# A change to a kernel

A Trainium2 kernel in Tile. Each change is traced through the code before it is run; then its result is given, and at the end why.

## The inputs

From the reference program:

~~~python
D_MODEL = 1024
BATCH = 1
SEQ = 2048
DEPTH = 2
CHUNK = 64
HEAD_DIM = 64
D_MIX = D_MODEL
A_WIDTH = D_MIX // 4
R_WIDTH = 3 * D_MIX // 8
F_WIDTH = 3 * D_MIX // 8
A_GROUPS = A_WIDTH // HEAD_DIM
R_HEADS = R_WIDTH // HEAD_DIM
F_HEADS = F_WIDTH // HEAD_DIM
A_BLOCK = 128
Q_BLOCK = 128
ROPE_THETA = 10000.0
EPS = 1e-6
A_COLS = 3 * A_WIDTH
R_COLS = 4 * R_WIDTH
F_COLS = 4 * F_WIDTH + F_HEADS
D_IN = A_COLS + R_COLS + F_COLS
kernel_name = "hybrid_gmlp_retention_fox_block"
_drawn_inputs = setup_inputs
def setup_inputs(seed: int = 0) -> dict:
    key = jax.random.key(seed)
    ks = jax.random.split(key, 9)
    f32 = jnp.float32
    x = jax.random.normal(ks[0], (BATCH, SEQ, D_MODEL), f32)
    pre_gain = 1.0 + 0.02 * jax.random.normal(ks[1], (DEPTH, D_MODEL), f32)
    post_gain = 1.0 + 0.02 * jax.random.normal(ks[2], (DEPTH, D_MODEL), f32)
    w_in = jax.random.normal(ks[3], (DEPTH, D_MODEL, D_IN), f32) * (D_MODEL ** -0.5)
    b_forget = 3.0 + 0.5 * jax.random.normal(ks[4], (DEPTH, F_HEADS), f32)
    a_norm_gain = 1.0 + 0.02 * jax.random.normal(ks[5], (DEPTH, A_GROUPS, HEAD_DIM), f32)
    a_spatial_w = jax.random.normal(ks[6], (DEPTH, A_GROUPS, A_BLOCK, A_BLOCK), f32) * (A_BLOCK ** -0.5)
    a_spatial_b = 1.0 + 0.02 * jax.random.normal(ks[7], (DEPTH, A_GROUPS, A_BLOCK), f32)
    w_out = jax.random.normal(ks[8], (DEPTH, D_MIX, D_MODEL), f32) * (D_MIX ** -0.5)
    return {"x": x, "pre_gain": pre_gain, "post_gain": post_gain, "w_in": w_in,
            "b_forget": b_forget, "a_norm_gain": a_norm_gain, "a_spatial_w": a_spatial_w,
            "a_spatial_b": a_spatial_b, "w_out": w_out}
def setup_inputs(seed=0):
    import zlib
    import numpy as np
    out = dict(_drawn_inputs(seed))
    spreads = {}
    factors = {}
    for name, (base, spread) in spreads.items():
        noise = np.random.default_rng([zlib.crc32(name.encode()), seed]).standard_normal(out[name].shape)
        drawn = base * np.exp(spread * noise) if base else spread * noise
        out[name] = __import__('jax').numpy.asarray(drawn.astype(out[name].dtype))
    for name, factor in factors.items():
        out[name] = (out[name] * factor).astype(out[name].dtype)
    return out
~~~

## The kernel

This version passes the check below.

~~~python
from contextlib import ExitStack
import numpy as np
import concourse.bass as bass
import concourse.tile as tile
from concourse import mybir
from concourse._compat import with_exitstack
from concourse.masks import make_identity
F32 = mybir.dt.float32
F32R = mybir.dt.float32r
AF = mybir.ActivationFunctionType
ALU = mybir.AluOpType
AX = mybir.AxisListType
PSUM = bass.MemoryType.PSUM
DRAM = bass.MemoryType.DRAM
P = 128
SEQ = 2048
DM = 1024
NT = SEQ // P
KT = DM // P
HD = 64
NSB = 4
EPS = 1e-6
BIG = 1e30
NU = 27
LEAD = 20
PRE = 14
TLEAD = 3
POOL_EVERY = 4
NS = 2
class Background:
    def __init__(self):
        self.active = []
    def add(self, gen):
        try:
            next(gen)
            self.active.append(gen)
        except StopIteration:
            pass
    def tick(self):
        for gen in list(self.active):
            try:
                next(gen)
            except StopIteration:
                self.active.remove(gen)
    def drain(self):
        while self.active:
            self.tick()
def wait(n):
    for _ in range(n):
        yield
@with_exitstack
def trunk(ctx, tc, a, out):
    nc = tc.nc
    mm = nc.tensor.matmul
    depth = a["w_in"].shape[0]
    const = ctx.enter_context(tc.tile_pool(name="const", bufs=1))
    dram = ctx.enter_context(tc.tile_pool(name="dram", bufs=1, space=DRAM))
    ps = ctx.enter_context(tc.tile_pool(name="ps", bufs=1, space=PSUM))
    big = ctx.enter_context(tc.tile_pool(name="big", bufs=4))
    tp = ctx.enter_context(tc.tile_pool(name="tp", bufs=2))
    up = ctx.enter_context(tc.tile_pool(name="up", bufs=NU))
    ctx.enter_context(tc.manual_schedule())
    bg = Background()
    def U(name, dt=F32):
        return up.tile([P, 1024], dt, name=name, tag="u")
    BANKS = {"S": (512, NS), "B": (512, 6 - NS), "D": (512, 2)}
    def bank(name, tag):
        n, bufs = BANKS[tag]
        return ps.tile([P, n], F32, name=name, tag=tag, bufs=bufs)
    def big_tile(name, dt=F32):
        return big.tile([P, KT, 512], dt, name=name, tag="big")
    def small(name, shape, bufs=4):
        return tp.tile(shape, F32, name=name, tag=name, bufs=bufs)
    def heads(ap):
        return ap.rearrange("p (h d) -> p h d", d=HD)
    ident = const.tile([P, P], F32, name="ident")
    make_identity(nc, ident)
    mhalf = const.tile([P, 2], F32, name="mhalf")
    nc.vector.memset(mhalf, -0.5)
    def load_const(name, shape, src):
        t = const.tile(shape, F32, name=name)
        nc.sync.dma_start(out=t, in_=src)
        return t
    def bcast(src, n, tag):
        t = const.tile([P, n], F32, name=tag, tag=tag)
        nc.sync.dma_start(out=t, in_=src.partition_broadcast(P))
        return t
    def load_gain(src):
        t = U("gain")
        nc.sync.dma_start(out=t, in_=src.partition_broadcast(P))
        return t
    def load_x(src):
        x = U("x")
        nc.sync.dma_start(out=x, in_=src)
        return x
    def rstd_of(pieces, junk):
        ss = small("ss", [P, 2])
        rs = small("rs", [P, 1])
        for i, (ap, c) in enumerate(pieces):
            nc.scalar.activation(out=junk[:, c], in_=ap, func=AF.Square, accum_out=ss[:, i:i + 1])
        sm = ss[:, 0:1]
        if len(pieces) == 2:
            nc.gpsimd.tensor_tensor(out=rs, in0=ss[:, 0:1], in1=ss[:, 1:2], op=ALU.add)
            sm = rs
        nc.gpsimd.tensor_scalar(out=rs, in0=sm, scalar1=1.0 / DM, scalar2=EPS, op0=ALU.mult, op1=ALU.add)
        nc.gpsimd.tensor_tensor(out=rs, in0=rs, in1=mhalf[:, 0:1], op=ALU.pow)
        return rs
    def norm(x, gain, hT, t, lag, tag):
        h = U("h")
        rs = rstd_of([(x, slice(0, DM))], h)
        nc.vector.scalar_tensor_tensor(out=h, in0=x, scalar=rs, in1=gain, op0=ALU.mult, op1=ALU.mult)
        yield from wait(lag)
        for g in range(2):
            pt = bank("pt", tag)
            for k in range(4):
                kk = 4 * g + k
                nc.tensor.transpose(pt[:, k * P:(k + 1) * P], h[:, kk * P:(kk + 1) * P], ident)
            nc.scalar.copy(out=hT[t // 4][:, 4 * g:4 * g + 4, (t % 4) * P:(t % 4 + 1) * P],
                           in_=pt.rearrange("p (k c) -> p k c", c=P))
            if g == 0:
                yield
    def split(src, on_pool=False):
        t = U("HL", F32R)
        n = 1
        for d in src.shape[1:]:
            n *= d
        H, L = t[:, 0:n], t[:, 512:512 + n]
        v = (lambda ap: ap) if len(src.shape) == 2 else (lambda ap: ap.rearrange("p (k c) -> p k c", c=src.shape[2]))
        nc.scalar.copy(out=v(H), in_=src)
        eng = nc.gpsimd if on_pool else nc.vector
        eng.tensor_tensor(out=v(L), in0=src, in1=v(H), op=ALU.subtract)
        return H, L
    def weight_gen(pieces, dst, pool=lambda k: True):
        pend = []
        for k in range(KT + 2):
            if k < KT:
                if k % 2 == 0:
                    f2 = U("wf")
                f = f2[:, (k % 2) * 512:(k % 2 + 1) * 512]
                off = 0
                for src, w in pieces:
                    ap = src[k]
                    o_ = f[:, off:off + w]
                    if len(ap.shape) == 3:
                        o_ = o_.rearrange("p (c e) -> p c e", c=ap.shape[1])
                    nc.sync.dma_start(out=o_, in_=ap)
                    off += w
                pend.append(f[:, :off])
            if k > 1:
                dst.append(split(pend[k - 2], on_pool=pool(k)))
            yield
    def in_proj(l, hT, w0, next_norm):
        w_in = a["w_in"][l].rearrange("(k p) e -> k p e", p=P)
        rz = w_in[:, :, 768:2304].rearrange("k p (c e) -> k p c e", c=4)
        az = w_in[:, :, 0:768].rearrange("k p (c e) -> k p c e", c=3)
        chunks = [("v", [(w_in[:, :, 3072:3456], 384), (w_in[:, :, 3840:3846], 6)]),
                  ("g", [(w_in[:, :, 3456:3840], 384)]),
                  ("q", [(w_in[:, :, 2304:2688], 384)]), ("k", [(w_in[:, :, 2688:3072], 384)])]
        chunks += [(("a", m), [(az[:, :, :, m * P:(m + 1) * P], 384)]) for m in range(2)]
        chunks += [(("r", m), [(rz[:, :, :, m * P:(m + 1) * P], 512)]) for m in range(3)]
        W = [w0] + [[] for _ in chunks[1:]]
        qk = [[dram.tile([2, 2, HD, SEQ], F32, name=f"qk{l}{w}{m}") for m in range(3)] for w in range(2)]
        vscr = dram.tile([SEQ, 6, P], F32, name=f"vscr{l}")
        cscr = dram.tile([6, SEQ], F32, name=f"cscr{l}")
        gscr = [dram.tile([512, 384], F32, name=f"gscr{l}{s}") for s in range(NSB)]
        y = [dram.tile([512, DM], F32, name=f"y{l}{s}") for s in range(NSB)]
        lg = const.tile([P, 6, NT], F32, name="lg", tag="lg")
        bf = bcast(a["b_forget"][l], 6, "bf")
        qbds = tp.tile([P, 2, 2, P], F32, name="qbds", tag="qbds", bufs=1)
        nc.gpsimd.memset(qbds, 0.0)
        def qk_post(which, m, b, z):
            zt = U("zHL", F32R)
            zH, zL = zt[:, 0:512], zt[:, 512:1024]
            if which == 0:
                nc.scalar.activation(out=zH, in_=z, func=AF.Copy, scale=-0.125)
                nc.vector.scalar_tensor_tensor(out=zL, in0=z, scalar=-0.125, in1=zH, op0=ALU.mult, op1=ALU.subtract)
            else:
                nc.scalar.copy(out=zH, in_=z)
                nc.vector.tensor_tensor(out=zL, in0=z, in1=zH, op=ALU.subtract)
            for e in range(2):
                for i, zz in enumerate((zH, zL)):
                    nc.sync.dma_start(out=qk[which][m][e, i, :, b * 512:(b + 1) * 512],
                                      in_=zz[e * HD:(e + 1) * HD, :].bitcast(F32))
        def qk_chunks(hs):
            for which in range(2):
                ci = 2 + which
                for b in range(4):
                    nxt = []
                    wg = None
                    for m in range(3):
                        z = bank("z", "D")
                        c = slice(m * P, (m + 1) * P)
                        if m == 0 and b == 3:
                            wg = weight_gen(chunks[ci + 1][1], W[ci + 1], lambda k: k % 3 > 0)
                            next(wg)
                            next(wg)
                        for k in range(KT):
                            wH, wL = W[ci][k]
                            H, L = hs[k]
                            mm(z, lhsT=wH[:, c], rhs=H, start=(k == 0), stop=False)
                            mm(z, lhsT=wH[:, c], rhs=L, start=False, stop=False)
                            mm(z, lhsT=wL[:, c], rhs=H, start=False, stop=(k == KT - 1))
                            if m == 2 and (which, b) != (1, 3):
                                nxt.append(split(hT[(b + 1) % 4][:, k]))
                            elif m == 2 and k == 4:
                                nxt = token_split(0)
                            if wg and (m == 2 or (k % 4 == 3 and len(W[ci + 1]) < 4)):
                                next(wg, None)
                            bg.tick()
                        qk_post(which, m, b, z)
                    hs = nxt
            return hs
        def v_post(t, z):
            vv = tp.tile([P, 6, 2, HD], F32R, name="vv", tag="w3", bufs=3)
            zv = heads(z[:, 0:384])
            nc.scalar.copy(out=vv[:, :, 0], in_=zv)
            nc.vector.tensor_tensor(out=vv[:, :, 1], in0=zv, in1=vv[:, :, 0], op=ALU.subtract)
            nc.vector.tensor_tensor(out=lg[:, :, t], in0=z[:, 384:390], in1=bf, op=ALU.add)
            nc.sync.dma_start(out=vscr[t * P:(t + 1) * P].rearrange("p h d -> p (h d)"),
                              in_=vv.rearrange("p h i d -> p (h i d)").bitcast(F32))
            if t == NT - 1:
                yield from cum_forget()
            yield
        def cum_forget():
            lgf = lg.rearrange("p h t -> p (h t)")
            e1 = tp.tile([P, 96], F32, name="e1", tag="at")
            nc.scalar.activation(out=e1, in_=lgf, func=AF.Abs)
            nc.scalar.activation(out=e1, in_=e1, func=AF.Exp, scale=-1.0)
            nc.scalar.activation(out=e1, in_=e1, func=AF.Ln, bias=1.0)
            nc.vector.scalar_tensor_tensor(out=lgf, in0=lgf, scalar=0.0, in1=e1, op0=ALU.min, op1=ALU.subtract)
            yield from wait(16)
            pt = bank("ct", "B")
            nc.tensor.transpose(pt[:96, :P], lgf, ident)
            lt = tp.tile([96, P], F32, name="lt", tag="at")
            nc.scalar.copy(out=lt, in_=pt[:96, :P])
            cs = tp.tile([96, P], F32, name="cs", tag="kT")
            nc.vector.tensor_tensor_scan(out=cs, data0=lt, data1=lt, initial=0.0, op0=ALU.add, op1=ALU.bypass)
            yield from wait(4)
            pt = bank("ct2", "B")
            mm(pt[:96, 0:1], lhsT=tri, rhs=cs[:, P - 1:P])
            off = small("off", [96, 1], bufs=1)
            nc.scalar.copy(out=off, in_=pt[:96, 0:1])
            nc.vector.tensor_scalar(out=cs, in0=cs, scalar1=off, scalar2=None, op0=ALU.add)
            nc.sync.dma_start(out=cscr.rearrange("h (t p) -> (h t) p", p=P), in_=cs)
        def g_post(t, z):
            th = tp.tile([P, 384], F32, name="th", tag="w3", bufs=3)
            nc.scalar.activation(out=th, in_=z[:, :384], func=AF.Tanh, scale=0.5)
            nc.vector.scalar_tensor_tensor(out=th, in0=th, scalar=1.0, in1=z[:, :384],
                                           op0=ALU.add, op1=ALU.mult)
            nc.sync.dma_start(out=gscr[t // 4][(t % 4) * P:(t % 4 + 1) * P, :], in_=th)
            yield
        state = {}
        def r_post(m, t, z):
            if t == 0:
                state["s"] = tp.tile([P, P], F32, name="sbd", tag="sbd")
                nc.gpsimd.memset(state["s"], 0.0)
            sbd = state["s"]
            zc = z[:, 0:256].rearrange("p (c d) -> p c d", d=32)
            w3 = tp.tile([P, 4, 256], F32, name="w3", tag="w3", bufs=3)
            t1, t2, rot = w3[:, 0], w3[:, 1], w3[:, 2]
            half = lambda ap, i: ap.rearrange("p (c s d) -> p c s d", s=2, d=32)[:, :, i]
            bc = lambda tab, n: tab[:, t].unsqueeze(1).to_broadcast([P, n, 32])
            nc.vector.tensor_tensor(out=t1.rearrange("p (c d) -> p c d", d=32), in0=zc, in1=bc(cos, 8), op=ALU.mult)
            nc.vector.tensor_tensor(out=t2.rearrange("p (c d) -> p c d", d=32), in0=zc, in1=bc(sin, 8), op=ALU.mult)
            nc.gpsimd.tensor_tensor(out=half(rot, 0), in0=half(t1, 0), in1=half(t2, 1), op=ALU.subtract)
            nc.gpsimd.tensor_tensor(out=half(rot, 1), in0=half(t1, 1), in1=half(t2, 0), op=ALU.add)
            v = tp.tile([P, P], F32, name="v", tag="v")
            nc.scalar.copy(out=v, in_=z[:, 256:384])
            th = tp.tile([P, P], F32, name="rth", tag="rth")
            nc.scalar.activation(out=th, in_=z[:, 384:512], func=AF.Tanh, scale=0.5)
            g = tp.tile([P, P], F32, name="rg", tag="rg")
            nc.vector.scalar_tensor_tensor(out=g, in0=th, scalar=1.0, in1=z[:, 384:512], op0=ALU.add, op1=ALU.mult)
            kd = tp.tile([P, P], F32, name="kd", tag="kd")
            nc.gpsimd.tensor_tensor(out=heads(kd), in0=heads(rot[:, 128:256]),
                                    in1=kdec[:, 2 * m:2 * m + 2].unsqueeze(2).to_broadcast([P, 2, HD]), op=ALU.mult)
            yield from wait(4)
            pt = bank("pt", "B")
            nc.tensor.transpose(pt[:, 0:P], rot[:, 0:P], ident)
            nc.tensor.transpose(pt[:, P:2 * P], rot[:, P:2 * P], ident)
            kT = tp.tile([P, P], F32, name="kT", tag="kT")
            nc.scalar.copy(out=kT, in_=pt[:, P:2 * P])
            qbd = qbds[:, t % 2]
            nc.scalar.copy(out=qbd[0:HD, 0], in_=pt[0:HD, 0:P])
            nc.scalar.copy(out=qbd[HD:P, 1], in_=pt[HD:P, 0:P])
            qd = tp.tile([P, P], F32, name="qd", tag="qd")
            nc.vector.tensor_tensor(out=qd, in0=pt[:, 0:P], in1=qdec[:, m], op=ALU.mult)
            yield from wait(2)
            sc = bank("sc", "B")
            mm(sc[:, 0:256], lhsT=kT, rhs=qbd.rearrange("p h i -> p (h i)"))
            kv = sc[:, 256:384]
            if t < NT - 1:
                mm(kv, lhsT=kd, rhs=v)
            at = tp.tile([P, 2, P], F32, name="at", tag="at")
            nc.vector.tensor_tensor(out=at, in0=sc[:, 0:256].rearrange("p (h i) -> p h i", i=P),
                                    in1=dmat[:, 2 * m:2 * m + 2], op=ALU.mult)
            o = bank("o", "B")
            mm(o[:, 0:P], lhsT=qd, rhs=sbd, start=True, stop=False)
            yield from wait(2)
            mm(o[:, 0:HD], lhsT=at[:, 0], rhs=v[:, 0:HD], start=False, stop=False)
            mm(o[:, HD:P], lhsT=at[:, 1], rhs=v[:, HD:P], start=False, stop=True)
            if t < NT - 1:
                for e in range(2):
                    r = slice(e * HD, (e + 1) * HD)
                    nc.vector.scalar_tensor_tensor(out=sbd[r, r], in0=sbd[r, r], scalar=sdec[r, m:m + 1],
                                                   in1=kv[r, r], op0=ALU.mult, op1=ALU.add)
            yield
            mv = small("mv", [P, 2, 2])
            for e in range(2):
                bs = small("bs", [P, 6])
                nc.vector.bn_stats(out=bs, in_=o[:, e * HD:(e + 1) * HD])
                nc.vector.bn_aggr(out=mv[:, e], in_=bs)
            hr = small("hr", [P, 2])
            nc.gpsimd.tensor_scalar(out=hr, in0=mv[:, :, 1], scalar1=4.0, scalar2=4.0 * EPS, op0=ALU.mult, op1=ALU.add)
            nc.gpsimd.tensor_tensor(out=hr, in0=hr, in1=mhalf, op=ALU.pow)
            yield from wait(4)
            yr = tp.tile([P, P], F32, name="yr", tag="yr")
            for e in range(2):
                c = slice(e * HD, (e + 1) * HD)
                nc.vector.tensor_scalar(out=yr[:, c], in0=o[:, c], scalar1=mv[:, e, 0:1], scalar2=hr[:, e:e + 1],
                                        op0=ALU.subtract, op1=ALU.mult)
            nc.gpsimd.tensor_tensor(out=yr, in0=yr, in1=g, op=ALU.mult)
            yield
            nc.sync.dma_start(out=y[t // 4][(t % 4) * P:(t % 4 + 1) * P, 256 + m * P:256 + (m + 1) * P], in_=yr)
        def a_setup():
            ws = U("ws")
            wsT = ws[:, 0:512].rearrange("p (g i) -> p g i", g=4)
            ag = ws[:, 512:768]
            wsl = tp.tile([P, 512], F32, name="wsl", tag="w3", bufs=3)
            nc.sync.dma_start(out=wsl.rearrange("p (g j) -> p g j", g=4), in_=a["a_spatial_w"][l].rearrange("g i j -> i g j"))
            bs2 = const.tile([P, 4], F32, name="bs2", tag="bs2")
            nc.sync.dma_start(out=bs2, in_=a["a_spatial_b"][l].rearrange("g i -> i g"))
            nc.sync.dma_start(out=ag, in_=a["a_norm_gain"][l].rearrange("g d -> (g d)").partition_broadcast(P))
            state["ag"] = ag
            state["ws"] = wsT, bs2
            yield from wait(8)
            pt = bank("pt", "B")
            for gi in range(4):
                c = slice(gi * P, (gi + 1) * P)
                nc.tensor.transpose(pt[:, c], wsl[:, c], ident)
            nc.scalar.activation(out=ws[:, 0:512], in_=pt, func=AF.Copy, scale=0.5)
            for gi in range(4):
                nc.gpsimd.memset(wsT[64:128, gi, 0:64], 0.0)
            nc.gpsimd.tensor_scalar(out=bs2, in0=bs2, scalar1=0.5, scalar2=None, op0=ALU.mult)
        def a_post(m, t, z):
            s, r = divmod(t, 4)
            if r == 0:
                state["vu"] = U("vu")
            vn, ug = (state["vu"][:, i * 512:(i + 1) * 512].rearrange("p (e r d) -> p e r d", e=2, r=4) for i in range(2))
            uv = tp.tile([P, 256], F32, name="uv", tag="at")
            nc.scalar.activation(out=uv, in_=z[:, 0:256], func=AF.Gelu_apprx_tanh)
            th = tp.tile([P, P], F32, name="rth", tag="rth")
            nc.scalar.activation(out=th, in_=z[:, 256:384], func=AF.Tanh, scale=0.5)
            g = tp.tile([P, P], F32, name="rg", tag="rg")
            nc.vector.scalar_tensor_tensor(out=g, in0=th, scalar=1.0, in1=z[:, 256:384], op0=ALU.add, op1=ALU.mult)
            nc.gpsimd.tensor_tensor(out=ug[:, :, r], in0=heads(uv[:, 0:P]), in1=heads(g), op=ALU.mult)
            mv = small("mv", [P, 2, 2])
            for e in range(2):
                bs = small("bs", [P, 6])
                nc.vector.bn_stats(out=bs, in_=uv[:, P + e * HD:P + (e + 1) * HD])
                nc.vector.bn_aggr(out=mv[:, e], in_=bs)
            hr = small("hr", [P, 2])
            nc.gpsimd.tensor_scalar(out=hr, in0=mv[:, :, 1], scalar1=EPS, scalar2=None, op0=ALU.add)
            nc.gpsimd.tensor_tensor(out=hr, in0=hr, in1=mhalf, op=ALU.pow)
            yield from wait(3)
            for e in range(2):
                nc.vector.tensor_scalar(out=vn[:, e, r], in0=uv[:, P + e * HD:P + (e + 1) * HD],
                                        scalar1=mv[:, e, 0:1], scalar2=hr[:, e:e + 1],
                                        op0=ALU.subtract, op1=ALU.mult)
            nc.gpsimd.tensor_tensor(out=vn[:, :, r], in0=vn[:, :, r], in1=heads(state["ag"][:, m * P:(m + 1) * P]), op=ALU.mult)
            if r < 3:
                return
            yield from wait(3)
            wsT, bs2 = state["ws"]
            sc = bank("sc", "B")
            for e in range(2):
                mm(sc[:, e * 256:(e + 1) * 256], lhsT=wsT[:, 2 * m + e], rhs=vn[:, e].rearrange("p r d -> p (r d)"))
            yield
            ya = tp.tile([P, 512], F32, name="ya", tag="w3", bufs=3)
            for e in range(2):
                nc.vector.scalar_tensor_tensor(
                    out=ya.rearrange("p (r e d) -> p r e d", r=4, e=2)[:, :, e],
                    in0=sc[:, e * 256:(e + 1) * 256].rearrange("p (r d) -> p r d", d=HD),
                    scalar=bs2[:, 2 * m + e:2 * m + e + 1], in1=ug[:, e], op0=ALU.add, op1=ALU.mult)
            nc.sync.dma_start(out=y[s][:, m * P:(m + 1) * P].rearrange("(r p) c -> p r c", p=P),
                              in_=ya.rearrange("p (r c) -> p r c", r=4))
        def token_split(t):
            return [split(hT[t // 4][:, 4 * g:4 * g + 4, (t % 4) * P:(t % 4 + 1) * P]) for g in range(2)]
        loads = FoxLoads(l, qk, vscr, cscr)
        fx = None
        cur = token_split(0)
        for ci in (0, 1, 4, 5, 6, 7, 8):
            kind, pieces = chunks[ci]
            n = sum(w for _, w in pieces)
            wg = weight_gen(chunks[ci + 1][1], W[ci + 1]) if ci + 1 < len(chunks) else None
            last = ci == len(chunks) - 1
            if ci == 4:
                cur = qk_chunks(cur)
            if kind == ("a", 0):
                bg.add(a_setup())
            for t in range(NT):
                if wg and t >= 3:
                    next(wg, None)
                nxt = []
                z = bank("z", "D")
                if ci == 0 and next_norm:
                    next_norm(t)
                for k in range(KT):
                    H, L = cur[k // 4]
                    wH, wL = W[ci][k]
                    c = slice((k % 4) * P, (k % 4 + 1) * P)
                    mm(z[:, :n], lhsT=H[:, c], rhs=wH[:, :n], start=(k == 0), stop=False)
                    mm(z[:, :n], lhsT=H[:, c], rhs=wL[:, :n], start=False, stop=False)
                    mm(z[:, :n], lhsT=L[:, c], rhs=wH[:, :n], start=False, stop=(k == KT - 1))
                    if ci == 1 and t == NT - 1:
                        nxt.append(split(hT[0][:, k]))
                    elif k == 0 and not (last and t == NT - 1):
                        nxt = token_split((t + 1) % NT)
                    bg.tick()
                    if fx and k % 2 and fx.chunks < PRE and t >= 10:
                        fx.s_step()
                        loads.issue()
                        fx.e_step()
                cur = nxt
                if kind == "v":
                    bg.add(v_post(t, z))
                elif kind == "g":
                    bg.add(g_post(t, z))
                elif kind[0] == "r":
                    bg.add(r_post(kind[1], t, z))
                else:
                    bg.add(a_post(kind[1], t, z))
                if last:
                    if t == 3:
                        loads.kv(0)
                        loads.issue(2)
                    if t == 7:
                        loads.q(0)
                        loads.q(1)
                        loads.c(0)
                        loads.issue(4)
                        fx = Fox(loads, gscr, y)
                    if t == 8:
                        loads.kv(1)
                        loads.issue(2)
        bg.drain()
        return fx, y
    class FoxLoads:
        def __init__(self, l, qk, vscr, cscr):
            self.qk, self.vscr, self.cscr = qk, vscr, cscr
            self.K, self.V, self.Q, self.C = {}, {}, {}, {}
            self.queue = []
        def kv(self, h):
            if h >= 6:
                return
            m, e = divmod(h, 2)
            t = big_tile("kv", F32R)
            K = t[:, 0:4].rearrange("p c n -> p (c n)")
            V = t[:, 4:8].rearrange("p c (b d) -> p (c b) d", d=P)
            self.queue.append((K, self.qk[1][m][e].rearrange("i d t -> (i d) t")))
            self.queue.append((V, self.vscr[:, h].rearrange("(t p) d -> p t d", p=P)))
            self.K[h], self.V[h] = K, V
        def q(self, u):
            if u >= 6 * NSB:
                return
            h, s = divmod(u, NSB)
            m, e = divmod(h, 2)
            t = U("q", F32R).rearrange("p (i n) -> p i n", i=2)
            for d in range(2):
                self.queue.append((t[d * HD:(d + 1) * HD], self.qk[0][m][e, :, :, s * 512:(s + 1) * 512].rearrange("i d n -> d i n")))
            self.Q[u] = t[:, 0], t[:, 1]
        def issue(self, n=1):
            for _ in range(min(n, len(self.queue))):
                o, i = self.queue.pop(0)
                nc.gpsimd.dma_start(out=o, in_=i)
        def c(self, h):
            if h >= 6:
                return
            self.C[h] = []
            for b in range(2):
                t = U("cbc")
                nc.sync.dma_start(out=t, in_=self.cscr[h, b * 1024:(b + 1) * 1024].partition_broadcast(P))
                self.C[h].append(t)
    class Fox:
        def __init__(self, loads, gscr, y):
            self.ld, self.gscr, self.y = loads, gscr, y
            self.S = [(h, s, r, c) for h in range(6) for s in range(NSB) for r in range(4) for c in range(s + 1)]
            self.V = [(h, s, j) for h in range(6) for s in range(NSB) for j in range(4 * s + 4)]
            self.si = 0
            self.chunks = 0
            self.cols = 0
            self.vcols = 0
            self.vi = 0
            self.ti = 0
            self.rows = {}
            self.exps = []
            self.den = {}
            self.rd = {}
            self.T = {}
            self.o2 = {}
            self.low = None
            self.cbds = {}
            self.diag = [(h, s, r) for h in range(6) for s in range(NSB) for r in range(4)]
        def cbd_step(self):
            if not self.diag:
                return
            h, s, r = self.diag.pop(0)
            n = (r + 1) * P
            cbd = tp.tile([P, 512], F32, name="cbd", tag="w3", bufs=3)
            nc.gpsimd.affine_select(out=cbd[:, :n], in_=self.ld.C[h][s // 2][:, (s % 2) * 512:(s % 2) * 512 + n],
                                    pattern=[[-1, n]], compare_op=ALU.is_ge, fill=BIG, base=r * P, channel_multiplier=1)
            self.cbds[h, s, r] = cbd
        def s_step(self):
            if self.si >= len(self.S):
                return
            h, s, r, c = self.S[self.si]
            self.si += 1
            self.chunks += 1
            self.cols += 512 if c < s else (r + 1) * P
            if (r, c) == (0, 0):
                self.ld.issue(len(self.ld.queue))
                self.ld.q(4 * h + s + 2)
                if s == 3:
                    self.wide = [big_tile("rows") for _ in range(2)]
            K, Q = self.ld.K[h], self.ld.Q[4 * h + s]
            n = 512 if c < s else (r + 1) * P
            qc = slice(r * P, (r + 1) * P)
            if c == 0:
                if r == 0:
                    self.den[h, s] = small("den", [P, 4, 2], bufs=6)
                self.prev = 3e38
                if (h, s, r) not in self.cbds:
                    self.cbd_step()
            S = bank("S", "S")
            kc = slice(c * 512, c * 512 + n)
            mm(S[:, :n], lhsT=Q[0][:, qc], rhs=K[:, kc], start=True, stop=False)
            mm(S[:, :n], lhsT=Q[1][:, qc], rhs=K[:, kc], start=False, stop=True)
            if c % 2 == 0 and c < s:
                if s == 3:
                    self.tile = self.wide[r // 2][:, 4 * (r % 2) + c:4 * (r % 2) + c + 2].rearrange("p a n -> p (a n)")
                else:
                    self.tile = U("row")
                row = self.tile[:, 0:512]
            elif c % 2:
                row = self.tile[:, 512:1024]
            elif r % 2 == 0:
                self.shared = U("row")
                row = self.shared[:, 0:512]
            else:
                row = self.shared[:, 512:1024]
            cb = self.cbds.pop((h, s, r)) if c == s else self.ld.C[h][c // 2][:, (c % 2) * 512:(c % 2 + 1) * 512]
            mn = small("mn", [P, 1], bufs=12)
            nc.vector.tensor_tensor_reduce(out=row[:, :n], in0=S[:, :n], in1=cb[:, :n],
                                           scale=1.0, scalar=self.prev, op0=ALU.add, op1=ALU.min, accum_out=mn)
            self.prev = mn
            self.rows[h, s, r, c] = row
            if c % 2:
                self.exps.append([self.tile[:, :512 + n], None, self.den[h, s][:, r, c // 2:c // 2 + 1]])
            elif c == s:
                self.exps.append([row[:, :n], None, self.den[h, s][:, r, c // 2:c // 2 + 1]])
            if c == s:
                for e in self.exps:
                    e[1] = e[1] or mn
                self.cbd_step()
        def e_step(self):
            if self.exps and self.exps[0][1] is not None:
                row, mn, den = self.exps.pop(0)
                nc.scalar.activation(out=row, in_=row, func=AF.Exp, scale=-1.0, bias=mn, accum_out=den)
        def t_step(self):
            if self.ti >= len(self.V):
                return
            h, s, j = self.V[self.ti]
            r0 = max(0, j - 4 * s)
            c0 = r0 * P
            T = bank("T", "B")
            for r in range(r0, 4):
                nc.tensor.transpose(T[:, r * P:(r + 1) * P], self.rows[h, s, r, j // 4][:, (j % 4) * P:(j % 4 + 1) * P], ident)
            t = U("PHL", F32R)
            PH, PL = t[:, 0:512], t[:, 512:1024]
            if POOL_EVERY and self.ti % POOL_EVERY == POOL_EVERY - 1:
                Ts = U("Ts")
                nc.scalar.copy(out=Ts[:, c0:512], in_=T[:, c0:])
                nc.gpsimd.tensor_scalar(out=PH[:, c0:], in0=Ts[:, c0:512], scalar1=1.0, scalar2=0.0, op0=ALU.mult, op1=ALU.add)
                nc.gpsimd.tensor_tensor(out=PL[:, c0:], in0=Ts[:, c0:512], in1=PH[:, c0:], op=ALU.subtract)
                self.T[self.ti] = PH, PL
                self.ti += 1
                return
            nc.scalar.copy(out=PH[:, c0:], in_=T[:, c0:])
            self.low = lambda: nc.vector.tensor_tensor(out=PL[:, c0:], in0=T[:, c0:], in1=PH[:, c0:], op=ALU.subtract)
            self.T[self.ti] = PH, PL
            self.ti += 1
        def l_step(self):
            if self.low:
                self.low()
            self.low = None
        def v_step(self):
            h, s, j = self.V[self.vi]
            m, e = divmod(h, 2)
            PH, PL = self.T.pop(self.vi)
            c0 = max(0, j - 4 * s) * P
            if j == 0:
                self.acc = bank("acc", "D")
            V = self.ld.V[h]
            mm(self.acc[:, c0:], lhsT=V[:, j], rhs=PH[:, c0:], start=(j == 0), stop=False)
            mm(self.acc[:, c0:], lhsT=V[:, j], rhs=PL[:, c0:], start=False, stop=(j == 4 * s + 3))
            self.vi += 1
            if j == 4 * s + 3:
                bg.add(self.finish(h, s, self.acc))
        def finish(self, h, s, acc):
            m, e = divmod(h, 2)
            if e == 0 and s % 2 == 0:
                self.o2[s // 2] = U("o2")
            o2 = self.o2[s // 2][:, (s % 2) * 512:(s % 2 + 1) * 512]
            yield
            lo = tp.tile([HD, 512], F32, name="lo", tag="w3", bufs=3)
            nc.scalar.copy(out=lo, in_=acc[HD:P, :])
            nc.vector.tensor_tensor(out=o2[e * HD:(e + 1) * HD], in0=acc[0:HD, :], in1=lo, op=ALU.add)
            if e == 0:
                self.rd[s] = small("rd", [P, 2, 4], bufs=6)
            rd = self.rd[s]
            den = self.den.pop((h, s))
            nc.vector.tensor_reduce(out=rd[:, e], in_=den[:, :, 0:s // 2 + 1], op=ALU.add, axis=AX.X)
            if e == 0:
                return
            nc.gpsimd.tensor_scalar(out=rd, in0=rd, scalar1=2.0, scalar2=None, op0=ALU.mult)
            gy = U("gy")
            g, yf = gy[:, 0:512], gy[:, 512:1024]
            nc.sync.dma_start(out=g.rearrange("p (r c) -> p r c", c=P),
                              in_=self.gscr[s][:, m * P:(m + 1) * P].rearrange("(r p) c -> p r c", p=P))
            yield
            yield
            yield
            nc.vector.reciprocal(out=rd, in_=rd)
            T = bank("oT", "B")
            for r in range(4):
                nc.tensor.transpose(T[:, r * P:(r + 1) * P], o2[:, r * P:(r + 1) * P], ident)
            yield
            q4 = lambda ap: ap.rearrange("p (r e d) -> p r e d", e=2, d=HD)
            nc.vector.tensor_tensor(out=q4(yf), in0=q4(T), in1=rd.rearrange("p e r -> p r e").unsqueeze(3).to_broadcast([P, 4, 2, HD]),
                                    op=ALU.mult)
            nc.gpsimd.tensor_tensor(out=yf, in0=yf, in1=g, op=ALU.mult)
            yield
            nc.sync.dma_start(out=self.y[s][:, 640 + m * P:640 + (m + 1) * P].rearrange("(r p) c -> p r c", p=P),
                              in_=yf.rearrange("p (r c) -> p r c", c=P))
    def fox(fx):
        ld = fx.ld
        while fx.exps and fx.exps[0][1] is not None:
            fx.e_step()
        for _ in range(TLEAD):
            fx.l_step()
            fx.t_step()
        for i, (h, s, j) in enumerate(fx.V):
            fx.e_step()
            if len(fx.exps) > 3:
                fx.e_step()
            fx.l_step()
            n = 0
            while n < 2 and fx.si < len(fx.S) and fx.cols < fx.vcols + LEAD * 512:
                fx.s_step()
                n += 1
            fx.vcols += 512 - max(0, j - 4 * s) * P
            fx.t_step()
            fx.v_step()
            ld.issue()
            bg.tick()
            if s == 0 and j == 3 and h > 0:
                ld.kv(h + 1)
            if s == 1 and j == 3:
                ld.c(h + 1)
            yield i
    def out_weights(l, dst):
        w = a["w_out"][l].rearrange("(k p) e -> k p e", p=P)
        pend = []
        for k in range(2 * KT + 2):
            if k < 2 * KT:
                if k % 2 == 0:
                    f = U("wf")
                    nc.sync.dma_start(out=f, in_=w[k // 2])
                pend.append(f[:, (k % 2) * 512:(k % 2 + 1) * 512])
            if k > 1:
                dst.append(split(pend[k - 2], on_pool=k % 3 > 0))
            yield
    def out_proj(l, y, W, x_src, x_dst, hT, next_w):
        post = load_gain(a["post_gain"][l])
        pre = load_gain(a["pre_gain"][l + 1]) if hT is not None else None
        def load_y(t):
            yt = U("y")
            nc.sync.dma_start(out=yt, in_=y[t // 4][(t % 4) * P:(t % 4 + 1) * P, :])
            return yt
        def y_T(ys, g):
            T = bank("yT", "B")
            for k in range(4):
                kk = 4 * g + k
                nc.tensor.transpose(T[:, k * P:(k + 1) * P], ys[:, kk * P:(kk + 1) * P], ident)
            return split(T)
        def o_post(t, wide):
            x = load_x(x_src(t))
            o = U("o")
            rs = rstd_of(wide, o)
            yield
            for ap, c in wide:
                nc.vector.scalar_tensor_tensor(out=o[:, c], in0=ap, scalar=rs, in1=post[:, c], op0=ALU.mult, op1=ALU.mult)
            nc.vector.tensor_tensor(out=o, in0=o, in1=x, op=ALU.add)
            nc.sync.dma_start(out=x_dst(t), in_=o)
            if hT is not None:
                yield
                yield from norm(o, pre, hT, t, 8, "B")
        ys = load_y(0)
        yield
        nys = load_y(1)
        cur = []
        for g in range(2):
            cur.append(y_T(ys, g))
            yield
        ys = nys
        yield
        wg = None
        for t in range(NT):
            oo = [bank("oo", "DS"[t % 2]) for _ in range(2)]
            wide = [(oo[g], slice(g * 512, (g + 1) * 512)) for g in range(2)]
            nxt = []
            if t == NT - 1 and next_w:
                wg = weight_gen(*next_w, lambda k: k % 3 > 0)
                next(wg)
                next(wg)
            for k in range(KT):
                H, L = cur[k // 4]
                c = slice((k % 4) * P, (k % 4 + 1) * P)
                w = W[2 * k], W[2 * k + 1]
                for x, i, first, last in ((H, 0, True, False), (H, 1, False, False), (L, 0, False, True)):
                    for g in range(2):
                        mm(oo[g], lhsT=x[:, c], rhs=w[g][i], start=(k == 0 and first), stop=(k == KT - 1 and last))
                if t + 1 < NT and k in (3, 4):
                    nxt.append(y_T(ys, k - 3))
                    if k == 4 and t + 2 < NT:
                        ys = load_y(t + 2)
                if wg:
                    next(wg, None)
                bg.tick()
            cur = nxt
            bg.add(o_post(t, wide))
    x_src = lambda t: a["x"][t * P:(t + 1) * P, :]
    pg = load_gain(a["pre_gain"][0])
    hT = [big_tile(f"hT{b}") for b in range(4)]
    W0 = []
    first_w = lambda l: [(a["w_in"][l].rearrange("(k p) e -> k p e", p=P)[:, :, 3072:3456], 384),
                         (a["w_in"][l].rearrange("(k p) e -> k p e", p=P)[:, :, 3840:3846], 6)]
    xq = {}
    def next_norm(t):
        if t + 4 < NT:
            xq[t + 4] = load_x(x_src(t + 4))
        if t + 3 < NT:
            bg.add(norm(xq.pop(t + 3), pg, hT, t + 3, 10, "B"))
    for t in range(4):
        xq[t] = load_x(x_src(t))
    gens = [norm(xq.pop(t), pg, hT, t, 1, "B") for t in range(3)]
    wg = weight_gen(first_w(0), W0, lambda k: k % 3 > 0)
    for g in gens:
        next(g)
        next(wg)
    for g in gens:
        for i in range(3):
            next(g, None)
            next(wg, None)
    for _ in wg:
        pass
    cos = load_const("cos", [P, NT, 32], a["cos"].rearrange("(t p) d -> p t d", p=P))
    sin = load_const("sin", [P, NT, 32], a["sin"].rearrange("(t p) d -> p t d", p=P))
    dmat = load_const("dmat", [P, 6, P], a["dmat"].rearrange("h j i -> j h i"))
    qdec = load_const("qdec", [P, 3, P], a["qdec"].rearrange("m p i -> p m i"))
    kdec = load_const("kdec", [P, 6], a["kdec"])
    sdec = load_const("sdec", [P, 3], a["sdec"])
    tri = load_const("tri", [96, 96], a["tri"])
    for l in range(depth):
        fx, y = in_proj(l, hT, W0, next_norm if l == 0 else None)
        W = []
        og = out_weights(l, W)
        for i in fox(fx):
            if i >= len(fx.V) - 22:
                next(og, None)
            if l == depth - 1 and i == len(fx.V) - 4:
                op = out_proj(l, y, W, x_src, lambda t: out[t * P:(t + 1) * P, :], None, None)
            elif i == len(fx.V) - 4:
                x1 = [dram.tile([P, DM], F32, name=f"x{l}{t}") for t in range(NT)]
                hT = [big_tile(f"hT{b}") for b in range(4)]
                W0 = []
                nw = first_w(l + 1)
                op = out_proj(l, y, W, x_src, lambda t, x1=x1: x1[t], hT, (nw, W0))
                x_src = lambda t, x1=x1: x1[t]
            if i >= len(fx.V) - 4:
                next(op)
        for _ in og:
            pass
        for _ in op:
            pass
        if l == depth - 1:
            bg.drain()
def tables():
    f = np.float32
    half = 32
    inv = f(10000.0) ** (-np.arange(half, dtype=f) / f(half))
    ang = np.arange(SEQ, dtype=f)[:, None] * inv[None, :]
    lg = np.log(1.0 - np.exp2(-5.0 - np.arange(6)))
    i = np.arange(P)
    allowed = (i[:, None] // 64) <= (i[None, :] // 64)
    dmat = np.exp(lg[:, None, None] * np.abs(i[:, None] - i[None, :])) * allowed * 0.125
    qd = np.exp(lg[:, None] * (i + 1.0)) * 0.125
    qdec = np.repeat(qd[:, None, :], HD, axis=1).reshape(3, P, P)
    kdec = np.exp(lg[None, :] * (P - 1.0 - i)[:, None])
    sdec = np.repeat(np.exp(lg * P).reshape(3, 2).T, HD, axis=0)
    c = np.arange(96)
    tri = (c[:, None] // NT == c[None, :] // NT) & (c[:, None] < c[None, :])
    t = dict(cos=np.cos(ang), sin=np.sin(ang), dmat=dmat, qdec=qdec, kdec=kdec, sdec=sdec, tri=tri)
    return {k: np.ascontiguousarray(v, dtype=f) for k, v in t.items()}
def kernel(**inputs):
    import concourse.bacc as bacc
    from concourse.bass_utils import run_bass_kernel_spmd
    arrays = {k: np.ascontiguousarray(v) for k, v in inputs.items()}
    b, s, d = arrays["x"].shape
    arrays["x"] = arrays["x"].reshape(s, d)
    arrays.update(tables())
    nc = bacc.Bacc("TRN2", target_bir_lowering=False, num_devices=1)
    a = {k: nc.dram_tensor(k, v.shape, mybir.dt.from_np(v.dtype), kind="ExternalInput").ap()
         for k, v in arrays.items()}
    out = nc.dram_tensor("out", (s, d), F32, kind="ExternalOutput").ap()
    with tile.TileContext(nc) as tc:
        trunk(tc, a, out)
    r = run_bass_kernel_spmd(nc, [arrays], core_ids=[0])
    return np.asarray(r.results[0]["out"]).reshape(b, s, d)
~~~

## The check

Each version is built for the chip and then run in the instruction-level simulator with its race detector on. The run must end, and the outputs must be finite and agree with the reference within bounds. A version can fail by a data race, a semaphore race, a deadlock, NaN or inf, wrong values, a read of memory that it has not written, or a refusal by the build. The simulator fills memory that was never written with NaN and refuses most reads of bytes that still belong to an earlier tile. Tile gives a tile its slot at its first write; tiles of one tag take their slots in the order in which the code first writes them, while other ready work may be reordered; a deadlock over slots is found when the kernel is built.

## Change 1, to the kernel above

~~~diff
--- before.py
+++ after.py
@@ -613,10 +613,12 @@
             yield
             lo = tp.tile([HD, 512], F32, name="lo", tag="w3", bufs=3)
             nc.scalar.copy(out=lo, in_=acc[HD:P, :])
+            yield
             nc.vector.tensor_tensor(out=o2[e * HD:(e + 1) * HD], in0=acc[0:HD, :], in1=lo, op=ALU.add)
             if e == 0:
                 self.rd[s] = small("rd", [P, 2, 4], bufs=6)
             rd = self.rd[s]
+            yield
             den = self.den.pop((h, s))
             nc.vector.tensor_reduce(out=rd[:, e], in_=den[:, :, 0:s // 2 + 1], op=ALU.add, axis=AX.X)
             if e == 0:
@@ -630,7 +632,7 @@
             yield
             yield
             nc.vector.reciprocal(out=rd, in_=rd)
-            T = bank("oT", "B")
+            T = bank("oT", "D")
             for r in range(4):
                 nc.tensor.transpose(T[:, r * P:(r + 1) * P], o2[:, r * P:(r + 1) * P], ident)
             yield
~~~

### Trace

1. The hunks, in order.
 - Hunk 1, first line: a `yield` between the ACT copy into `lo` (tag "w3", 3 bufs) and the Vector add that reads `acc` (PSUM tag "D", 2 bufs) and `lo`. Second line: a `yield` before `self.den.pop`.
 - Hunk 2: `T = bank("oT", "B")` becomes tag "D". Shape stays [128, 512] F32, one bank. "D" has 2 slots, "B" has 4, "S" has 2.

2. Timetable of `finish`. `bg.add` runs to the opening `yield`. With the last `v_step` at trip i, the same trip's `bg.tick()` emits the `lo` copy. Tick i+1 emits the add and `rd`; tick i+2 the reduce and, for e=1, the `gy` load. The next three `yield`s put `reciprocal` and the oT transposes at tick i+5, the multiply into `yf` at i+6 and the store at i+7. Before the change the oT came at i+3.

3. Does the longer life of `lo` starve "w3"? The other user in this phase is `cbd`. At trip i+1, before the add, at most two `s_step`s run. The worst case is s=0: cbd_k is live, `lo` is live, cbd_k+1 takes the third slot, cbd_k is read by its `tensor_tensor_reduce` and cbd_k+2 takes its slot. Three slots suffice, and `lo` goes at i+1.

4. Is `den` still right? `small("den", ..., bufs=6)` is keyed by (h, s) and popped one or two trips later under the same key. The allocations run ahead by LEAD=20 chunks; a head has 4+8+12+16=40 chunks, so few blocks are outstanding. The key and writer are unchanged, and `self.rd[s]` is captured in the local `rd` before the new yield.

5. oT in "D", middle of a head: after (1,1) ends at trip i, acc(1,2) takes the other slot at i+1 and lasts 12 trips. acc(1,1) is last read by the add at i+1, so oT at i+5 takes that slot and is read at i+6. The next acc comes at i+13. This closes.

6. oT at a head boundary: (1,3) ends at i. acc(2,0) starts at i+1 and ends at i+4; acc(2,1) is first written at i+5 by `v_step`, before that trip's tick. It takes the slot of acc(1,3). The oT of (1,3) at tick i+5 then needs the slot of acc(2,0), whose add is emitted later in the same tick, by the next generator. Is that a cycle? The add sits on Vector and its inputs need only the matmuls of trip i+4 and the `lo` copy, both issued before oT. Vector holds nothing ahead of it that needs oT, so the PE stalls and goes on. No cycle between engines here.

7. The last block, (5,3), e=1. Its last `v_step` is the final trip of `fox`; that tick emits `lo`. The fourth `next(op)` stops at the `yield` before `for t in range(NT)`, and `for _ in og` does not tick. Then `out_proj` runs t=0: `oo = [bank("oo", "DS"[t % 2]) for _ in range(2)]` takes both "D" slots, both first written in k=0. One of them waits for the add of (5,3), emitted at the k=0 tick; Vector can run it, so that wait ends.

8. The ticks of t=0: k=0 the add, k=1 the reduce and `gy`, k=2 and k=3 plain yields, k=4 `reciprocal` and the oT transposes. At k=4 both "D" slots belong to oo[0] and oo[1], with matmuls for k=5, 6, 7 still to come (`stop=(k == KT - 1 and last)`). Their readers are in `o_post`, added only after k=7.

9. Can oT obtain a slot? It needs all accesses of one `oo` finished. Those include PE matmuls that the code writes after the oT transposes, and the Square activations behind them. Under `tc.manual_schedule()` the PE takes its instructions in code order, and the Trainium skill has MATMULs start and complete in program order. So the transposes wait for `oo`, and `oo` waits behind the transposes. The old tag "B" was not held by `oo`, and `y_T` there frees its bank at once through `split`.

10. Could reordering break the cycle? Only if the k=5..7 matmuls were moved ahead of oT on the PE; a manually ordered kernel gives no printed ground for that. Values and bytes elsewhere are intact: y[3] is loaded first at t=10, long after the k=6 store.

11. Forecast: the slot cycle of step 9 occurs at the end of layer 0 on every schedule that keeps code order on the PE, and the build should find it before anything runs. The remaining doubt is a scheduler that hoists the later matmuls.

Verdict before the run: it deadlocks (chance of passing: 6 in 100).

### Result

The version deadlocked.

~~~text
DeadlockException: Deadlock detected!
Tile oT_13163 (needed by I-13164, InstMatmult from kernel.py::637) is waiting for a slot of tag 'D' of pool 'ps' (bufs=2); all of that tag's slots are held by oo_13107, oo_13108.
If the tiles on a line above must be live at the same time, raise bufs= for their tag or give some of them another tag.
  line 827, in kernel: with tile.TileContext(nc) as tc:
~~~

## Trying a fix

Steps 8 and 9 found it: `oT_13163`, wanted by I-13164 at line 637, has tag "D" with bufs=2, both held by `oo_13107` and `oo_13108`. Only block (5,3) meets `oo`, so this repair gives that one transpose a slot outside "D"; "B" turns over.

~~~diff
--- before.py
+++ after.py
@@ -633,5 +633,5 @@
             yield
             nc.vector.reciprocal(out=rd, in_=rd)
-            T = bank("oT", "D")
+            T = bank("oT", "B" if (h, s) == (5, 3) else "D")
             for r in range(4):
                 nc.tensor.transpose(T[:, r * P:(r + 1) * P], o2[:, r * P:(r + 1) * P], ident)
~~~

At k=4 of t=0 the last oT takes a "B" slot. The earlier holders, the final T tiles of `fox` and the two `yT` banks, already have their readers written, so nothing behind oT is needed. The other eleven blocks keep "D", where slots come back through adds that need no oT. PSUM stays at eight banks. The remaining doubt is a slot cycle in layer 1 or in "u", as `gy` is now stored at k=6. Chance of passing: 91 in 100.

The patched version passed the check.

The run confirms that one slot outside "D" for block (5,3) is enough, in both layers; nothing was run on a chip. The forecast's "the two `yT` banks" is short: four are written before this `oT`, all with their readers written. The patch cures the fault for the check and gives up the new tag for that block; the added yields stay. Draining `bg` before the first `oo` is another place, untried.

## Why change 1 failed

The rule, from the message and the code: a first write waits until a slot of its tag is released, and an `oo` is released only after its last matmul and the reads in `o_post`. Under `tc.manual_schedule()` the matmuls for k=5, 6 and 7 stand behind the transposes on the tensor engine. In the first kernel `oT` used "B", which `oo` never takes.

On a chip. The build stops while the instructions are being ordered, so no program exists and nothing reaches a chip.

The trace in hindsight. Steps 7 to 9 decided it and hold. Step 4 is loose in "popped one or two trips later": `lo` is copied at tick i and the pop comes at tick i+2, so it is two trips; nothing depends on it. The deadlock settles the doubt in step 10: the later matmuls were not moved ahead of `oT`. The message does not name the layer, so step 11's "end of layer 0" is likely, not shown. The patched version keeps "D" for the other eleven blocks of each layer and passes, which bears out steps 5 and 6.

To carry over. When a PSUM tile in a background generator moves to another tag, follow its ticks past the end of its own loop, and check whether the next phase holds every slot of that tag across an accumulation whose later matmuls are written after the new tile's first write.
